# A change to a kernel

A Trainium2 kernel in raw Bass. Each change is traced through the code before it is run; then its result is given, and at the end why.

## The inputs

From the reference program:

~~~python
D_MODEL = 1024
BATCH = 1
SEQ = 256
DEPTH = 2
N_MIXERS = 2
N_GLA_LAYERS = (DEPTH + 1) // 2
N_ATTN_LAYERS = DEPTH // 2
GRID_W = 64
GLA_HEADS = 4
GLA_KEY_DIM = D_MODEL // 2
GLA_VAL_DIM = D_MODEL
GLA_DK = GLA_KEY_DIM // GLA_HEADS
GLA_DV = GLA_VAL_DIM // GLA_HEADS
GLA_GATE_RANK = 16
GLA_GATE_NORMALIZER = 16.0
GLA_CHUNK = 64
GLA_IN_DIM = 2 * GLA_KEY_DIM + 2 * GLA_VAL_DIM + 2 * GLA_GATE_RANK
ATTN_HEAD_DIM = 128
ATTN_Q_HEADS = D_MODEL // ATTN_HEAD_DIM
ATTN_KV_HEADS = 2
ATTN_GROUP = ATTN_Q_HEADS // ATTN_KV_HEADS
ATTN_QKV_DIM = (ATTN_Q_HEADS + 2 * ATTN_KV_HEADS) * ATTN_HEAD_DIM
QUERY_BLOCK = 128
ROPE_THETA = 10000.0
ROPE_PAIRS_PER_AXIS = ATTN_HEAD_DIM // 4
D_FF = 2816
CONV_WIDTH = 3
NORM_EPS = 1e-6
N_A = (DEPTH + 1) // 2
N_B = DEPTH // 2
WIDTH = 3 * D_MODEL // 2
LRU_HEADS = 12
LRU_BLOCK = WIDTH // LRU_HEADS
CONV_A = 4
CONV_B = 3
LRU_C = 8.0
_drawn_inputs = setup_inputs
def setup_inputs(seed=0):
    out = dict(first_inputs(seed))
    for name, value in second_inputs(seed + 1).items():
        if name != "x":
            out[name + "_2"] = value
    return out
def setup_inputs(seed=0):
    import zlib
    import numpy as np
    out = dict(_drawn_inputs(seed))
    spreads = {}
    factors = {'norm_mix': 3.498,
     'norm_ffn': 4.679,
     'gla_norm': 7.648,
     'attn_q_norm': 8.0,
     'attn_k_norm': 8.0,
     'ffn_b_conv': 4.774,
     'norm_g_2': 3.184,
     'a_conv_b_2': 9.587,
     'a_gate_b_2': 33.029,
     'final_g_2': 8.026}
    for name, (base, spread) in spreads.items():
        noise = np.random.default_rng([zlib.crc32(name.encode()), seed]).standard_normal(out[name].shape)
        drawn = base * np.exp(spread * noise) if base else spread * noise
        out[name] = __import__('jax').numpy.asarray(drawn.astype(out[name].dtype))
    for name, factor in factors.items():
        out[name] = (out[name] * factor).astype(out[name].dtype)
    return out
~~~

## The kernel

This version passes the check below. Parts that the changes do not touch are left out, as marked.

~~~python
import math
from contextlib import ExitStack
import numpy as np
import concourse.bass as bass
from concourse import mybir
P = 128
D = 1024
S = 256
T = S // P
KC = D // P
EPS = 1e-6
GLA_HEADS, GLA_DK, GLA_DV, GLA_RANK, CHUNK = 4, 128, 256, 16, 64
GLA_KEYS = GLA_HEADS * GLA_DK
GATE_NORM = 16.0
Q_HEADS, KV_HEADS, HD = 8, 2, 128
GROUP = Q_HEADS // KV_HEADS
D_FF = 2816
WIDTH = 1536
LRU_HEADS = WIDTH // P
# ... lines 20 to 22 left out
RING = 6
FFN_ITERS = D_FF // 256
LRU_ITERS = LRU_HEADS // 2
# ... lines 26 to 29 left out
U_KV = U_FFN[0] + FFN_UNITS
U_AQ, U_AO = U_KV + 2, U_KV + 6
# ... lines 32 to 41 left out
C_GB = C_FFN[1] + 8 * D_FF // P
C_LCONV = C_GB + 2 * GLA_HEADS
# ... lines 44 to 46 left out
N_PAR = C_SCONV + 3 * SC_ITERS
R_FINAL, R_QN, R_KN = 0, D, D + HD
N_ROW = R_KN + HD
def generations():
    g, f, first, full = 0, 0, {}, {}
    stages = [("norm_mix0", 4, 4), ("rank", 1, 1), ("q", 2, 0), ("k", 2, 0), ("z", 4, 4),
# ... lines 53 to 59 stand in the diff
    for name, banks, signals in stages:
        first[name], full[name] = g, f + 1
# ... lines 62 to 75 stand in the diff
        for kind, e in (("x", j), ("g", j), ("d", j - 2)):
            if 0 <= e < LRU_ITERS:
                units[kind, e] = u
                u += 1
    assert u == U_SC
# ... lines 81 to 89 stand in the diff
XN = {"mix0": 0, "gla": 2, "ffn0": 4, "mix1": 6, "ffn1": 8, "lru": 10, "sc": 12}
HH = {"mix0": 0, "turn": 4, "ffn0": 8, "mix1": 12, "heads": 16, "ffn1": 24, "lru": 28, "sc": 32}
N_CONSTS = 3
STEP_FFN = [0, FFN_ITERS]
STEP_LRU = 2 * FFN_ITERS
STEP_SC = STEP_LRU + LRU_ITERS
RMS = {"mix0": 0, "gla": 2, "ffn0": 4, "mix1": 6, "k": 8, "q": 9, "ffn1": 11, "lru": 13, "sc": 15, "final": 17}
SUMS = {"mix0": 0, "gla": 2, "ffn0": 4, "mix1": 6, "ffn1": 8, "lru": 10, "sc": 12, "final": 14}
class Chain:
    def __init__(self, eng, sem):
        self.eng, self.sem, self.n, self.per, self.i = eng, sem, 0, 0, 0
    def mark(self, ins):
        ins.then_inc(self.sem, 1)
        self.n += 1
    def wait(self):
        self.eng.wait_ge(self.sem, self.n + self.per * self.i)
# ... lines 106 to 110 left out
def two_block_kernel(nc, x_in, stream, par_in, row_in, wr_in, gup_in, gatew_in, rope_in, out):
    f32, f32r, u32 = mybir.dt.float32, mybir.dt.float32r, mybir.dt.uint32
    ALU, ACT, AX = mybir.AluOpType, mybir.ActivationFunctionType, mybir.AxisListType
    ctx = ExitStack()
    with ctx:
        def sem(name):
            return ctx.enter_context(nc.semaphore(name))
        top = (nc.sbuf_base + 63) // 64 * 64
        def put(name, shape, dt=f32, at=None):
            nonlocal top
            offset = top if at is None else at
            if at is None:
                top += (4 * int(np.prod(shape[1:])) + 31) // 32 * 32
            return nc.alloc_sbuf_tensor_at(name, shape, dt, offset=offset)
# ... lines 125 to 129 left out
        h_hi = put("h_hi", [P, KC, S], f32r)
        h_lo = put("h_lo", [P, KC, S], f32r)
        par = put("par", [P, N_PAR])
        row = put("row", [P, N_ROW])
        wr = put("wr", [P, KC, 2 * GLA_RANK])
        gup = put("gup", [2 * GLA_RANK, 2, GLA_KEYS])
        rope = put("rope", [P, T, 2, HD])
        ident = put("ident", [P, P])
        causal = put("causal", [P, T, P])
# ... lines 139 to 145 stand in the diff
        xn_at = top
        xn = put("xn", [P, T, D])
        a_hi = put("a_hi", [P, 2, 2, S], f32r)
        a_lo = put("a_lo", [P, 2, 2, S], f32r)
        stage_at = top
        gatew_at = nc.sbuf_usable_end // 64 * 64 - 4 * LRU_HEADS * 2 * P
        gatew = put("gatew", [P, LRU_HEADS, 2 * P], at=gatew_at)
        def stage(at, end, *buffers):
            made = []
            for name, shape in buffers:
                made.append(put(name, shape, at=at))
                at += (4 * int(np.prod(shape[1:])) + 31) // 32 * 32
            assert at <= end, (buffers[0][0], at - end)
            return made
        sbuf_end = nc.sbuf_usable_end
        v, qT, kT, la = stage(stage_at, sbuf_end, ("v", [P, T, D]), ("qT", [P, GLA_HEADS, S]),
                              ("kT", [P, GLA_HEADS, S]), ("la", [P, 2, GLA_HEADS, S]))
        wr_hi = put("wr_hi", [P, KC, 2 * GLA_RANK], f32r, at=stage_at)
        wr_lo = put("wr_lo", [P, KC, 2 * GLA_RANK], f32r, at=stage_at + 4 * KC * 2 * GLA_RANK)
        lt, = stage(xn_at, stage_at, ("lt", [P, 2, GLA_HEADS, S]))
        ep, en, ed, dd, qd, ki, kd, qt, kt = stage(
            xn_at, stage_at, *((n, [P, 2, S]) for n in ("ep", "en", "ed", "dd", "qd", "ki", "kd")),
# ... lines 168 to 177 stand in the diff
        pt = put("pt", [P, 2, T, S], at=xn_at)
        kn = put("kn", [P, T, KV_HEADS * HD], at=xn_at + 4 * D + 2 * D)
        pm = put("pm", [P, 2, T, S], at=xn_at + 4 * D)
        xc, gg, rg, ig, ug, iu = stage(stage_at, gatew_at, *((n, [P, 2, S]) for n in ("xc", "gg", "rg", "ig", "ug", "iu")))
        xb, sgate, su, aa = stage(xn_at, xn_at + 4 * T * D, *((n, [P, 2, S]) for n in ("xb", "sgate", "su", "aa")))
        yy, actl = ig, iu
        cgs, pp, ct, sgs, ys, acts = stage(stage_at, gatew_at, *((n, [P, S]) for n in ("cgs", "pp", "ct", "sgs", "ys", "acts")))
        ring = ctx.enter_context(nc.psum_tensor("ring", [P, 4, 512], f32))
        acc = ctx.enter_context(nc.psum_tensor("acc", [P, T, D], f32))
# ... lines 187 to 193 left out
        used = sem("used")
        filled = sem("filled")
        ring_free = sem("ring_free")
        acc_free = [sem(f"acc_free{t}") for t in range(T)]
        sumsq = sem("sumsq")
        head_sumsq = sem("head_sumsq")
        rms_ready = sem("rms_ready")
        xn_ready = sem("xn_ready")
        h_hi_ready = sem("h_hi_ready")
# ... lines 203 to 205 left out
        dd_ready, exps_ready, prod_ready = sem("dd_ready"), sem("exps_ready"), sem("prod_ready")
        v_ready, sg_ready = sem("v_ready"), sem("sg_ready")
        taps_ready = sem("taps_ready")
# ... lines 209 to 216 stand in the diff
        branch_free = sem("branch_free")
        conv_ready = sem("conv_ready")
        gate_free = sem("gate_free")
        branch_used = sem("branch_used")
        out_ready, out_stored = sem("out_ready"), sem("out_stored")
        act_own, dve_own, pool_own = sem("act_own"), sem("dve_own"), sem("pool_own")
        block = ctx.enter_context(nc.Block())
        @block.sync
        def _(sp):
# ... lines 226 to 230 left out
            sp.dma_start(par[:, :], par_in).then_inc(consts_loaded, 16)
            sp.dma_start(wr[:, :, :], wr_in.rearrange("p (c n) -> p c n", c=KC)).then_inc(consts_loaded, 16)
# ... lines 233 to 251 left out
                sp.dma_start(out[0, t * P:(t + 1) * P, :], xn[:, t, :]).then_inc(out_stored, 16)
            sp.wait_ge(out_stored, 16 * T)
        @block.gpsimd
# ... lines 255 to 261 stand in the diff
            own.wait()
            nc.gpsimd.affine_select(out=ident[:, :], in_=ident[:, :], compare_op=ALU.is_equal, fill=0.0,
                                    base=0, pattern=[[-1, P]], channel_multiplier=1).then_inc(made, 1)
# ... lines 265 to 270 left out
            def rms(first, n, width):
                own.mark(nc.gpsimd.tensor_scalar(mean[:, first:first + n], stat[:, first:first + n],
                                                 1.0 / width, EPS, ALU.mult, ALU.add))
                own.wait()
                nc.gpsimd.tensor_tensor(rstd[:, first:first + n], mean[:, first:first + n],
                                        power[:, first:first + n], ALU.pow).then_inc(rms_ready, 1)
# ... lines 277 to 288 left out
            pool.wait_ge(filled, FULL["norm_mix1"] + 3)
            pool.wait_ge(rows_loaded, 32)
            for n, r in ((0, R_QN), (1, R_KN)):
                def weight(a, m):
                    return row[:, a:a + m].unsqueeze(1).to_broadcast([P, T, m])
                half = HD // 2
                nc.gpsimd.tensor_tensor(tabs[:, n, 0, :, :], rope[:, :, 0, :], weight(r, HD), ALU.mult).then_inc(tables_ready, 1)
                nc.gpsimd.tensor_tensor(tabs[:, n, 1, :, 0:half], rope[:, :, 1, 0:half], weight(r + half, half),
                                        ALU.mult).then_inc(tables_ready, 1)
                nc.gpsimd.tensor_tensor(tabs[:, n, 1, :, half:HD], rope[:, :, 1, half:HD], weight(r, half),
                                        ALU.mult).then_inc(tables_ready, 1)
            pool.wait_ge(head_sumsq, 1)
            rms(16, T * KV_HEADS, HD)
# ... lines 302 to 314 stand in the diff
        def _(act):
            own = Chain(act, act_own)
            def split(u, i=0, half=False):
                n = UNIT // 2 if half else UNIT
                act.wait_ge(raw_loaded[u % RAW], 16 * (u // RAW + 1) + 16 * (RING // RAW) * i)
                if u >= RING:
                    act.wait_ge(used, u - RING + 1 + RING * i)
                nc.scalar.activation(w_hi[:, u % RING, 0:n], raw[:, u % RAW, 0:n], ACT.Copy).then_inc(hi_split, 1)
            def sums(t, name):
                if name != "mix0":
                    act.wait_ge(acc_free[t], FREED[name])
                nc.scalar.activation(xn[:, t, :], x[:, t, :], ACT.Square, accum_out=stat[:, t:t + 1]).then_inc(sumsq, 1)
            def turned(name):
                for b in range(4):
                    act.wait_ge(filled, FULL["norm_" + name] + b)
# ... lines 330 to 347 left out
            for d in range(2):
                for b in range(2):
                    g = GEN["z"] + 2 * d + b
                    act.wait_ge(filled, FULL["z"] + 2 * d + b)
                    for k in range(2):
                        h = 2 * b + k
                        c = C_GB + GLA_HEADS * d + h
                        last = nc.scalar.activation(lt[:, d, h, :], ring[:, g % 4, k * S:(k + 1) * S], ACT.Abs,
                                                    bias=par[:, c:c + 1])
# ... lines 357 to 396 left out
            def ffn(n):
                B, G, C, J = U_FFN[n], GEN[f"ffn{n}"], C_FFN[n], STEP_FFN[n]
# ... lines 399 to 431 left out
            act.wait_ge(ring_free, GEN["kv"] + 2)
            nc.scalar.activation(sq[:, 0:T * KV_HEADS * HD].rearrange("p (t n) -> p t n", t=T), kv[:, :, 0:KV_HEADS * HD],
                                 ACT.Square).then_inc(sq_ready, 1)
# ... lines 435 to 460 stand in the diff
            turned("ffn1")
            split(U_FFN[1] + 4)
# ... lines 463 to 466 left out
            for j in range(LRU_ITERS + 1):
                e, plan = j - 1, LRU_AHEAD[j]
                if j < LRU_ITERS:
                    act.wait_ge(used, LRU_UNIT["x", j] + 1)
                    if j:
                        act.wait_ge(conv_ready, j)
                    nc.scalar.activation(xb[:, :, :], ring[:, BRANCH_BANK, :].rearrange("p (k s) -> p k s", k=2),
                                         ACT.Copy).then_inc(branch_free, 1)
                if j:
                    for k in range(2):
                        act.wait_ge(filled, FULL["lru"] + 2 * e + k)
                        for r, buf in ((0, rg), (1, ig)):
                            c = C_LGB + 2 * (2 * e + k) + r
                            last = nc.scalar.activation(buf[:, k, :], ring[:, HEAD_BANK + k, r * S:(r + 1) * S],
                                                        ACT.Sigmoid, bias=par[:, c:c + 1])
                            own.mark(last) if r == 0 else last.then_inc(ri_ready, 1)
                    own.wait()
                    if e == 0:
                        act.wait_ge(sp4_ready, 1)
# ... lines 486 to 496 stand in the diff
                    act.wait_ge(branch_free, j + 1)
                    for k in range(2):
                        c = C_LCONV + 5 * (2 * j + k)
# ... lines 500 to 505 stand in the diff
                    nc.scalar.activation(sgate[:, :, :], ring[:, GATE_BANK, :].rearrange("p (k s) -> p k s", k=2),
                                         ACT.Sigmoid).then_inc(gate_ready, 1)
                for u in plan[1:2]:
                    split(u)
                if j:
                    act.wait_ge(act_ready, STEP_LRU + e + 1)
                    act.wait_ge(used, LRU_UNIT["d", e - 2] + 1 if e >= 2 else U_LRU)
                    nc.scalar.activation(a_hi[:, e % 2, :, :], actl[:, :, :], ACT.Copy).then_inc(a_hi_ready, 1)
# ... lines 514 to 519 left out
            def sc_step(e, i=0, splits=3):
                act.wait_ge(used, up_unit(U_SC, e, 0) + 1 + 6 * i)
                nc.scalar.activation(cgs[:, :], ring[:, (GEN["sc"] + 2 * e) % 4, 0:S], ACT.Copy).then_inc(cg_ready, 1)
                act.wait_ge(used, up_unit(U_SC, e, 1) + 1 + 6 * i)
                nc.scalar.activation(sgs[:, :], ring[:, (GEN["sc"] + 2 * e + 1) % 4, S:2 * S], ACT.Silu).then_inc(gate_ready, 1)
# ... lines 525 to 547 left out
        def _(dve):
            own = Chain(dve, dve_own)
            def split(u, i=0, half=False):
                n = UNIT // 2 if half else UNIT
                dve.wait_ge(hi_split, u + 1 + RING * i)
                nc.vector.tensor_tensor(w_lo[:, u % RING, 0:n], raw[:, u % RAW, 0:n], w_hi[:, u % RING, 0:n].bitcast(f32),
                                        ALU.subtract).then_inc(lo_split, 1)
# ... lines 555 to 575 left out
            def two(bank):
                return ring[:, bank % 4, :].rearrange("p (k s) -> p k s", k=2)
# ... lines 578 to 632 left out
            for d in range(2):
# ... lines 634 to 638 left out
                for h in range(GLA_HEADS):
                    order = slice(None) if d == 0 else slice(S - 1, None, -1)
# ... lines 641 to 688 left out
            for t in range(T):
                dve.wait_ge(rms_ready, RMS["gla"] + t + 1)
                for h in range(GLA_HEADS):
                    at = slice(h * GLA_DV, (h + 1) * GLA_DV)
# ... lines 693 to 700 left out
            def ffn(n):
                B, G, C, J = U_FFN[n], GEN[f"ffn{n}"], C_FFN[n], STEP_FFN[n]
                def conv(e, i, k):
                    dve.wait_ge(taps_ready, 2 * J + 2 * e + k + 1 + 4 * i)
                    bank = (G + 2 * e + k) % 4
                    for tap, out_at, in_at in ((0, slice(1, S), slice(0, S - 1)), (2, slice(0, S - 1), slice(1, S))):
                        for half in range(2):
                            c = C + 8 * (2 * e + k) + 4 * half + tap + 32 * i
                            lo = half * S
# ... lines 710 to 717 left out
                def step(e, i=0):
# ... lines 719 to 726 left out
                    nc.vector.tensor_tensor(a_lo[:, e % 2, :, :], actf[:, :, :], a_hi[:, e % 2, :, :].bitcast(f32),
                                            ALU.subtract).then_inc(a_lo_ready, 1)
# ... lines 729 to 742 left out
            split(U_KV + 5)
            dve.wait_ge(used, U_KV + 2)
# ... lines 745 to 759 stand in the diff
            dve.wait_ge(sq_ready, 1)
            nc.vector.tensor_reduce(out=stat[:, 16:16 + NK], in_=sq[:, 0:NK * HD].rearrange("p (g n) -> p g n", g=NK),
                                    axis=AX.X, op=ALU.add).then_inc(head_sumsq, 1)
            split(U_AO + 1)
            dve.wait_ge(rms_ready, RMS["k"] + 1)
            dve.wait_ge(tables_ready, 6)
            for t in range(T):
                scale = rstd[:, 16 + t * KV_HEADS:16 + (t + 1) * KV_HEADS].unsqueeze(2).to_broadcast([P, KV_HEADS, HD])
                own.mark(nc.vector.tensor_tensor(kn[:, t, :].rearrange("p (h n) -> p h n", h=KV_HEADS),
                                                 kv[:, t, 0:KV_HEADS * HD].rearrange("p (h n) -> p h n", h=KV_HEADS), scale, ALU.mult))
                own.wait()
# ... lines 771 to 817 stand in the diff
            turned("ffn1")
            split(U_FFN[1] + 4)
# ... lines 820 to 823 left out
            for j in range(LRU_ITERS + 1):
                e, plan = j - 1, LRU_AHEAD[j]
                if j:
                    dve.wait_ge(ri_ready, 2 * e + 2)
                    own.wait()
                    dve.wait_ge(conv_ready, e + 1)
# ... lines 830 to 835 stand in the diff
                                                            op0=ALU.add, op1=ALU.mult))
                    own.wait()
                    dve.wait_ge(sqrt_ready, e + 1)
                    own.mark(nc.vector.tensor_tensor(iu[:, :, :], su[:, :, :], iu[:, :, :], ALU.mult))
                    own.wait()
                    for k in range(2):
                        own.mark(nc.vector.tensor_tensor_scan(out=yy[:, k, :], data0=aa[:, k, :], data1=iu[:, k, :], initial=0.0,
                                                              op0=ALU.mult, op1=ALU.add))
# ... lines 844 to 862 stand in the diff
                    dve.wait_ge(gate_ready, STEP_LRU + j + 1)
                    nc.vector.tensor_tensor(gg[:, :, :], two(GATE_BANK), sgate[:, :, :], ALU.mult).then_inc(gate_free, 1)
                for u in plan[1:2]:
                    split(u)
                if j:
                    dve.wait_ge(a_hi_ready, STEP_LRU + e + 1)
                    nc.vector.tensor_tensor(a_lo[:, e % 2, :, :], actl[:, :, :], a_hi[:, e % 2, :, :].bitcast(f32),
                                            ALU.subtract).then_inc(a_lo_ready, 1)
# ... lines 871 to 876 left out
            def sc_step(e, i=0, splits=3):
                g = GEN["sc"] + 2 * e
                dve.wait_ge(cg_ready, e + 1 + 2 * i)
                nc.vector.tensor_tensor(pp[:, :], ring[:, g % 4, S:2 * S], cgs[:, :], ALU.mult).then_inc(ring_free, 1)
# ... lines 881 to 919 left out
        def _(pe):
            PARTS = ((0, 0), (0, 1), (1, 0))
            h_parts, w_parts, a_parts = (h_hi, h_lo), (w_hi, w_lo), (a_hi, a_lo)
            def ready(u, i=0):
                pe.wait_ge(lo_split, u + 1 + RING * i)
            def bank(g, i=0):
                if g >= 4:
                    pe.wait_ge(ring_free, g - 3 + 4 * i)
            def turn(name, g0, f_hook=None):
                for t in range(T):
                    pe.wait_ge(xn_ready, XN[name] + t + 1)
                    for kc in range(KC):
# ... lines 932 to 934 left out
                        lo = (kc % 2) * S + t * P
# ... lines 936 to 938 left out
            def wide(u, b, i=0, h_count=None, g=None, free=None):
# ... lines 940 to 945 left out
                for f in range(2):
                    for kc in range(KC):
                        if h_count is not None and f == 0 and kc % 2 == 0:
                            pe.wait_ge(ring_free, h_count + kc // 2 + 1)
                        for n, (a, c) in enumerate(PARTS):
                            lo = kc * 256 + f * P
# ... lines 952 to 969 left out
            def of_h(a, kc, t):
                return h_parts[a][:, kc, t * P:(t + 1) * P]
            def project(u0):
                for n in range(4):
                    tall(u0 + n, of_h, (2 * n, 2 * n + 1), first=n == 0, end=n == 3)
# ... lines 975 to 1004 left out
            def scores(h):
# ... lines 1006 to 1009 left out
                for t in range(T):
                    lo = t * P
# ... lines 1012 to 1031 left out
            for t in range(T):
                pe.wait_ge(sg_ready, t + 1)
                for h in range(GLA_HEADS):
                    if t == 0:
                        pe.wait_ge(ring_free, GEN["att"] + 2 * h + 2)
                    at = slice(h * GLA_DV, (h + 1) * GLA_DV)
                    far = (1 - t) * P
                    nc.tensor.matmul(acc[:, t, at], qT[:, h, t * P:(t + 1) * P], v[:, t, at], start=True, stop=False,
                                     skip_group_check=True)
# ... lines 1041 to 1047 left out
            def ffn(n):
                B, G, J = U_FFN[n], GEN[f"ffn{n}"], STEP_FFN[n]
# ... lines 1050 to 1068 left out
            for n in range(2):
                ready(U_KV + n)
                for j in range(4):
                    kc = 4 * n + j
                    if kc % 2 == 0:
                        pe.wait_ge(ring_free, GEN["norm_mix1"] + kc // 2 + 1)
                    for t in range(T):
                        g = GEN["kv"] + t
                        if kc == 0:
                            bank(g)
                        for m, (a, c) in enumerate(PARTS):
# ... lines 1080 to 1132 stand in the diff
            turn("lru", GEN["norm_lru"])
            pe.wait_ge(gatew_loaded, 16)
            for j in range(LRU_ITERS + 2):
                if j < LRU_ITERS:
                    first = GEN["norm_lru"] if j == 0 else None
                    wide(LRU_UNIT["x", j], BRANCH_BANK, h_count=first, free=(branch_free, j) if j else (ring_free, GEN["lru"]))
                if 1 <= j <= LRU_ITERS:
                    e = j - 1
                    pe.wait_ge(conv_ready, e + 1)
                    if e:
                        pe.wait_ge(ri_ready, 2 * e)
                    for k in range(2):
# ... lines 1145 to 1148 left out
                        last.then_inc(filled, 1)
# ... lines 1150 to 1245 left out
    both = np.stack([np.concatenate([cos, cos], axis=1), np.concatenate([-sin, sin], axis=1)], axis=1)
# ... lines 1247 to 1275 left out
~~~

## The check

Each version is built for the chip and then run in the instruction-level simulator with its race detector on. The run must end, and the outputs must be finite and agree with the reference within bounds. A version can fail by a data race, a semaphore race, a deadlock, NaN or inf, wrong values, a read of memory that it has not written, or a refusal by the build. The simulator fills memory that was never written with NaN and refuses most reads of bytes that still belong to an earlier tile.

## Change 1, to the kernel above

~~~diff
--- before.py
+++ after.py
@@ -53,7 +53,6 @@
               ("att", 2 * GLA_HEADS, 2 * GLA_HEADS), ("o", 0, T), ("norm_turn", 4, 4),
               ("norm_ffn0", 4, 4), ("ffn0", 2 * FFN_ITERS, 0),
               ("norm_mix1", 4, 4), ("kv", 2, 0), ("kT", 1, 1), ("qT", 4, 4),
-              ("heads", 3 * Q_HEADS, 3 * Q_HEADS),
               ("norm_ffn1", 4, 4), ("ffn1", 2 * FFN_ITERS, 0),
               ("norm_lru", 4, 4), ("lru", 0, 2 * LRU_ITERS),
               ("norm_sc", 4, 4), ("sc", 2 * SC_ITERS, 0)]
@@ -62,14 +61,6 @@
         g, f = g + banks, f + signals
     return first, full
 GEN, FULL = generations()
-def head_gens():
-    order, n = {}, 0
-    for h in range(Q_HEADS + 2):
-        for kind, head in (("s", h), ("p", h - 1), ("o", h - 2)):
-            if 0 <= head < Q_HEADS:
-                order[kind, head] = n
-                n += 1
-    return order
 def lru_plan():
     units, u = {}, U_LRU
     for j in range(LRU_ITERS + 2):
@@ -81,9 +72,10 @@
     return units
 def up_unit(base, e, k):
     return base + k if e == 0 else base + 3 * e - 1 + k
-HEAD_AT = head_gens()
 LRU_UNIT = lru_plan()
 BRANCH_BANK, GATE_BANK, HEAD_BANK = 0, 1, 2
+SCORE_BANKS = [GEN["qT"] % 4, (GEN["qT"] + 1) % 4]
+TURNED_BANK, OUT_BANK = (GEN["qT"] + 2) % 4, (GEN["qT"] + 3) % 4
 LRU_AHEAD = [[97, 98, 99], [100, 101], [102, 103, 104], [105, 106, 107], [108, 109, 110], [111, 112, 113], []]
 LRU_AHEAD = [[U_LRU - 92 + u for u in step] for step in LRU_AHEAD]
 FREED = {"ffn0": 1, "mix1": 2, "ao": 3, "ffn1": 4, "lru": 5, "sc": 6, "final": 7}
@@ -139,7 +131,6 @@
         chunk_on = put("chunk_on", [P, S])
         zeros = put("zeros", [P, 512], f32r)
         power = put("power", [P, 20])
-        root = put("root", [P, 2])
         rt = put("rt", [2 * GLA_RANK, S])
         stat, mean, rstd = (put(n, [P, 20]) for n in ("stat", "mean", "rstd"))
         sp4, sp8, lam_e, lam_s, lam_q, lam_p = (put(n, [P, LRU_HEADS]) for n in ("sp4", "sp8", "lam_e", "lam_s", "lam_q", "lam_p"))
@@ -168,10 +159,10 @@
             ("qt", [P, 2, P]), ("kt", [P, 2, P]))
         sg = put("sg", [P, T, D], at=h_at + 4 * KC * S)
         cacc, sgl, actf = stage(stage_at, gatew_at, ("cacc", [P, 2, 2, S]), ("sgl", [P, 2, S]), ("actf", [P, 2, S]))
-        qn, qr, kv, kr, kT2 = stage(
-            stage_at, sbuf_end, ("qn", [P, T, D]), ("qr", [P, T, D]), ("kv", [P, T, 2 * KV_HEADS * HD]),
-            ("kr", [P, T, KV_HEADS * HD]), ("kT2", [P, KV_HEADS, S]))
-        qT2 = put("qT2", [P, Q_HEADS, S], at=stage_at)
+        qT2, qr, kv, kr, kT2, pos, neg = stage(
+            stage_at, sbuf_end, ("qT2", [P, Q_HEADS, S]), ("qr", [P, T, D]), ("kv", [P, T, 2 * KV_HEADS * HD]),
+            ("kr", [P, T, KV_HEADS * HD]), ("kT2", [P, KV_HEADS, S]),
+            ("pos", [P, T, Q_HEADS]), ("neg", [P, T, Q_HEADS]))
         rtmp, tabs, nb, sm, mx = stage(xn_at + 4 * D, stage_at, ("rtmp", [P, D]), ("tabs", [P, 2, 2, T, HD]),
                                    ("nb", [P, 2, T]), ("sm", [P, 2, T]), ("mx", [P, 2, T]))
         sq = put("sq", [P, D], at=xn_at)
@@ -209,8 +200,15 @@
         gate_ready = sem("gate_ready")
         act_ready = sem("act_ready")
         a_hi_ready, a_lo_ready = sem("a_hi_ready"), sem("a_lo_ready")
+        q_tile = sem("q_tile")
         sq_ready, roped = sem("sq_ready"), sem("roped")
+        scale_ready = sem("scale_ready")
         nb_ready, exp_ready = sem("nb_ready"), sem("exp_ready")
+        scores_ready = sem("scores_ready")
+        probs_ready = sem("probs_ready")
+        probs_turned = sem("probs_turned")
+        pt_ready = sem("pt_ready")
+        o_ready, o_free = sem("o_ready"), sem("o_free")
         lam_ready, sp4_ready = sem("lam_ready"), sem("sp4_ready")
         ri_ready, tanh_ready, decay_ready, sqrt_ready = (sem(n) for n in ("ri_ready", "tanh_ready", "decay_ready", "sqrt_ready"))
         cg_ready = sem("cg_ready")
@@ -255,7 +253,6 @@
         def _(pool):
             own = Chain(pool, pool_own)
             own.mark(nc.gpsimd.memset(power[:, :], -0.5))
-            own.mark(nc.gpsimd.memset(root[:, :], 0.5))
             nc.gpsimd.memset(zeros[:, :].bitcast(f32), 0.0).then_inc(made, 1)
             for b in (ident, causal, chunk_on):
                 own.mark(nc.gpsimd.memset(b[:, :] if b is not causal else b[:, :, :], 1.0))
@@ -302,13 +299,13 @@
             for t in range(T):
                 pool.wait_ge(head_sumsq, t + 2)
                 rms(Q_HEADS * t, Q_HEADS, HD)
+                pool.wait_ge(rms_ready, RMS["q"] + t + 1)
+                for buf, sign in ((pos, 1), (neg, -1)):
+                    nc.gpsimd.tensor_scalar(buf[:, t, :], rstd[:, Q_HEADS * t:Q_HEADS * (t + 1)], sign * HD ** -0.5, None,
+                                            ALU.mult).then_inc(scale_ready, 1)
             rms_of_x("ffn1")
             pool.dma_start(gatew[:, :, :], gatew_in.rearrange("p (h n) -> p h n", h=LRU_HEADS)).then_inc(gatew_loaded, 16)
             rms_of_x("lru")
-            for e in range(LRU_ITERS):
-                pool.wait_ge(tanh_ready, 2 * e + 2)
-                nc.gpsimd.tensor_tensor(su[:, :, :], ug[:, :, :], root[:, 0:2].unsqueeze(2).to_broadcast([P, 2, S]),
-                                        ALU.pow).then_inc(sqrt_ready, 1)
             rms_of_x("sc")
             rms_of_x("final")
         @block.scalar
@@ -435,26 +432,36 @@
             split(U_AO)
             split(U_AO + 1)
             for t in range(T):
-                act.wait_ge(used, U_AQ + 4)
+                if t == 0:
+                    act.wait_ge(q_tile, 1)
+                else:
+                    act.wait_ge(used, U_AQ + 4)
                 act.wait_ge(head_sumsq, t + 1)
                 nc.scalar.activation(sq[:, :], acc[:, t, :], ACT.Square).then_inc(sq_ready, 1)
-            split(U_AO + 2)
-            split(U_AO + 3)
-            for h in range(Q_HEADS + 2):
+                if t == 0:
+                    split(U_AO + 2)
+                    split(U_AO + 3)
+            act.wait_ge(scale_ready, 2 * T)
+            for h in range(Q_HEADS + 3):
                 if h < Q_HEADS:
-                    g = GEN["heads"] + HEAD_AT["s", h]
                     act.wait_ge(nb_ready, h + 1)
+                    if h >= 2:
+                        act.wait_ge(probs_turned, h - 1)
                     for t in range(T):
-                        nc.scalar.activation(pm[:, h % 2, t, :], ring[:, g % 4, t * S:(t + 1) * S], ACT.Exp,
-                                             bias=nb[:, h % 2, t:t + 1], scale=HD ** -0.5,
+                        nc.scalar.activation(pm[:, h % 2, t, :], ring[:, SCORE_BANKS[h % 2], t * S:(t + 1) * S], ACT.Exp,
+                                             bias=nb[:, h % 2, t:t + 1], scale=pos[:, t, h:h + 1],
                                              accum_out=sm[:, h % 2, t:t + 1]).then_inc(exp_ready, 1)
-                if h >= 2:
-                    act.wait_ge(filled, FULL["heads"] + HEAD_AT["o", h - 2])
-                    g = GEN["heads"] + HEAD_AT["o", h - 2]
-                    nc.scalar.activation(h_hi[:, h - 2, :], ring[:, g % 4, 0:S], ACT.Copy).then_inc(h_hi_ready, 1)
-                if h in (2, 5):
-                    split(U_AO + 4 + h // 5)
-            for u in range(U_AO + 6, U_AO + 8):
+                e = h - 2
+                if 0 <= e < Q_HEADS:
+                    act.wait_ge(probs_turned, e + 1)
+                    nc.scalar.activation(pt[:, e % 2, :, :], ring[:, TURNED_BANK, :].rearrange("p (k s) -> p k s", k=2),
+                                         ACT.Copy).then_inc(pt_ready, 1)
+                e = h - 3
+                if e >= 0:
+                    act.wait_ge(o_ready, e + 1)
+                    nc.scalar.activation(h_hi[:, e, :], ring[:, OUT_BANK, (e % 2) * S:(e % 2 + 1) * S],
+                                         ACT.Copy).then_inc(h_hi_ready, 1)
+            for u in range(U_AO + 4, U_AO + 8):
                 split(u)
             for t in range(T):
                 sums(t, "ffn1")
@@ -486,11 +493,6 @@
                     for k in range(2):
                         h = 2 * e + k
                         nc.scalar.activation(ug[:, k, :], rg[:, k, :], ACT.Tanh, scale=sp4[:, h:h + 1]).then_inc(tanh_ready, 1)
-                    for k in range(2):
-                        h = 2 * e + k
-                        nc.scalar.activation(aa[:, k, :], rg[:, k, :], ACT.Exp, scale=sp8[:, h:h + 1]).then_inc(decay_ready, 1)
-                for u in plan[:1]:
-                    split(u)
                 if j < LRU_ITERS:
                     if j:
                         act.wait_ge(branch_used, j)
@@ -500,6 +502,15 @@
                         last = nc.scalar.activation(xc[:, k, :], xb[:, k, :], ACT.Identity,
                                                     scale=par[:, c + 3:c + 4], bias=par[:, c + 4:c + 5])
                     last.then_inc(taps_ready, 1)
+                if j:
+                    for k in range(2):
+                        h = 2 * e + k
+                        nc.scalar.activation(aa[:, k, :], rg[:, k, :], ACT.Exp, scale=sp8[:, h:h + 1]).then_inc(decay_ready, 1)
+                    act.wait_ge(tanh_ready, 2 * e + 2)
+                    nc.scalar.activation(su[:, :, :], ug[:, :, :], ACT.Sqrt).then_inc(sqrt_ready, 1)
+                for u in plan[:1]:
+                    split(u)
+                if j < LRU_ITERS:
                     act.wait_ge(used, LRU_UNIT["g", j] + 1)
                     if j:
                         act.wait_ge(gate_free, j)
@@ -745,15 +756,20 @@
             for t in range(T):
                 nc.vector.tensor_copy(kv[:, t, :], ring[:, (GEN["kv"] + t) % 4, :]).then_inc(ring_free, 1)
             split(U_AO)
-            def rotate(o, a, tmp, heads, n, t):
+            def rotate(o, a, tmp, heads, n, t, freed=None):
                 half = HD // 2
                 view = a.rearrange("p (h a n) -> p h a n", h=heads, a=2)
                 own.mark(nc.vector.tensor_tensor(o.rearrange("p (h n) -> p h n", h=heads), a.rearrange("p (h n) -> p h n", h=heads),
                                                  tabs[:, n, 0, t, :].unsqueeze(1).to_broadcast([P, heads, HD]), ALU.mult))
                 for side in range(2):
-                    own.mark(nc.vector.tensor_tensor(
+                    last = nc.vector.tensor_tensor(
                         tmp.rearrange("p (h a n) -> p h a n", h=heads, a=2)[:, :, side, :], view[:, :, 1 - side, :],
-                        tabs[:, n, 1, t, side * half:(side + 1) * half].unsqueeze(1).to_broadcast([P, heads, half]), ALU.mult))
+                        tabs[:, n, 1, t, side * half:(side + 1) * half].unsqueeze(1).to_broadcast([P, heads, half]), ALU.mult)
+                    if side == 1 and freed is not None:
+                        last.then_inc(freed, 1)
+                        dve.wait_ge(freed, FREED["ao"])
+                    else:
+                        own.mark(last)
                 own.wait()
                 return nc.vector.tensor_tensor(o, o, tmp, ALU.add)
             NK = T * KV_HEADS
@@ -771,47 +787,44 @@
                 rotate(kr[:, t, :], kn[:, t, :], rtmp[:, t * 256:t * 256 + KV_HEADS * HD], KV_HEADS, 1, t).then_inc(roped, 1)
             dve.wait_ge(roped, T)
             for t in range(T):
+                if t == 0:
+                    dve.wait_ge(q_tile, 1)
+                else:
+                    dve.wait_ge(used, U_AQ + 4)
+                rotate(qr[:, t, :], acc[:, t, :], rtmp[:, :], Q_HEADS, 0, t, freed=acc_free[t]).then_inc(roped, 1)
                 dve.wait_ge(sq_ready, t + 2)
                 nc.vector.tensor_reduce(out=stat[:, t * Q_HEADS:(t + 1) * Q_HEADS],
                                         in_=sq[:, :].rearrange("p (g n) -> p g n", g=Q_HEADS), axis=AX.X, op=ALU.add).then_inc(head_sumsq, 1)
-                dve.wait_ge(rms_ready, RMS["q"] + t + 1)
-                scale = rstd[:, t * Q_HEADS:(t + 1) * Q_HEADS].unsqueeze(2).to_broadcast([P, Q_HEADS, HD])
-                nc.vector.tensor_tensor(qn[:, t, :].rearrange("p (h n) -> p h n", h=Q_HEADS),
-                                        acc[:, t, :].rearrange("p (h n) -> p h n", h=Q_HEADS), scale, ALU.mult).then_inc(acc_free[t], 1)
-                dve.wait_ge(acc_free[t], FREED["ao"])
-                rotate(qr[:, t, :], qn[:, t, :], rtmp[:, :], Q_HEADS, 0, t).then_inc(roped, 1)
                 dve.wait_ge(roped, T + t + 1)
-            dve.wait_ge(filled, FULL["kT"])
-            nc.vector.tensor_copy(kT2[:, :, :], two(GEN["kT"])).then_inc(ring_free, 1)
+                if t == 0:
+                    split(U_AO + 2)
+                    dve.wait_ge(filled, FULL["kT"])
+                    nc.vector.tensor_copy(kT2[:, :, :], two(GEN["kT"])).then_inc(ring_free, 1)
             for b in range(4):
                 dve.wait_ge(filled, FULL["qT"] + b)
                 nc.vector.tensor_copy(qT2[:, 2 * b:2 * b + 2, :], two(GEN["qT"] + b)).then_inc(ring_free, 1)
-            split(U_AO + 2)
-            split(U_AO + 3)
-            for h in range(Q_HEADS + 2):
+            dve.wait_ge(scale_ready, 2 * T)
+            for h in range(Q_HEADS + 3):
                 if h < Q_HEADS:
-                    at = HEAD_AT["s", h]
-                    dve.wait_ge(filled, FULL["heads"] + at)
-                    own.mark(nc.vector.reduce_max(mx[:, h % 2, :], two(GEN["heads"] + at), AX.X))
+                    dve.wait_ge(scores_ready, h + 1)
+                    if h >= 2:
+                        dve.wait_ge(probs_ready, h - 1)
+                    own.mark(nc.vector.reduce_max(mx[:, h % 2, :], two(SCORE_BANKS[h % 2]), AX.X))
                     own.wait()
-                    nc.vector.tensor_scalar(nb[:, h % 2, :], mx[:, h % 2, :], -HD ** -0.5, None, ALU.mult).then_inc(nb_ready, 1)
-                    dve.wait_ge(exp_ready, 2 * h + 2)
-                    own.mark(nc.vector.reciprocal(mx[:, h % 2, :], sm[:, h % 2, :]))
+                    nc.vector.tensor_tensor(nb[:, h % 2, :], mx[:, h % 2, :], neg[:, :, h], ALU.mult).then_inc(nb_ready, 1)
+                e = h - 1
+                if 0 <= e < Q_HEADS:
+                    dve.wait_ge(exp_ready, 2 * e + 2)
+                    own.mark(nc.vector.reciprocal(mx[:, e % 2, :], sm[:, e % 2, :]))
                     own.wait()
-                    nc.vector.tensor_tensor(pm[:, h % 2, :, :], pm[:, h % 2, :, :], mx[:, h % 2, :].unsqueeze(2).to_broadcast([P, T, S]),
-                                            ALU.mult).then_inc(ring_free, 1)
-                if 1 <= h <= Q_HEADS:
-                    at = HEAD_AT["p", h - 1]
-                    dve.wait_ge(filled, FULL["heads"] + at)
-                    nc.vector.tensor_copy(pt[:, (h - 1) % 2, :, :], two(GEN["heads"] + at)).then_inc(ring_free, 1)
-                if h >= 2:
-                    at = HEAD_AT["o", h - 2]
-                    dve.wait_ge(h_hi_ready, HH["heads"] + h - 1)
-                    nc.vector.tensor_tensor(h_lo[:, h - 2, :], ring[:, (GEN["heads"] + at) % 4, 0:S], h_hi[:, h - 2, :].bitcast(f32),
-                                            ALU.subtract).then_inc(ring_free, 1)
-                if h in (2, 5):
-                    split(U_AO + 4 + h // 5)
-            for u in range(U_AO + 6, U_AO + 8):
+                    nc.vector.tensor_tensor(pm[:, e % 2, :, :], pm[:, e % 2, :, :], mx[:, e % 2, :].unsqueeze(2).to_broadcast([P, T, S]),
+                                            ALU.mult).then_inc(probs_ready, 1)
+                e = h - 3
+                if e >= 0:
+                    dve.wait_ge(h_hi_ready, HH["heads"] + e + 1)
+                    nc.vector.tensor_tensor(h_lo[:, e, :], ring[:, OUT_BANK, (e % 2) * S:(e % 2 + 1) * S], h_hi[:, e, :].bitcast(f32),
+                                            ALU.subtract).then_inc(o_free, 1)
+            for u in range(U_AO + 3, U_AO + 8):
                 split(u)
             residual(3, U_AO + 4)
             normed("ffn1")
@@ -830,6 +843,20 @@
                     if e:
                         dve.wait_ge(a_lo_ready, STEP_LRU + e)
                     nc.vector.tensor_tensor(iu[:, :, :], ig[:, :, :], xc[:, :, :], ALU.mult).then_inc(branch_used, 1)
+                if j < LRU_ITERS:
+                    dve.wait_ge(taps_ready, 2 * STEP_LRU + j + 1)
+                    for back in (1, 2, 3):
+                        for k in range(2):
+                            c = C_LCONV + 5 * (2 * j + k) + 3 - back
+                            last = nc.vector.scalar_tensor_tensor(
+                                out=xc[:, k, back:S], in0=xb[:, k, 0:S - back], scalar=par[:, c:c + 1],
+                                in1=xc[:, k, back:S], op0=ALU.mult, op1=ALU.add)
+                            if (back, k) != (3, 1):
+                                own.mark(last)
+                        if back < 3:
+                            own.wait()
+                    last.then_inc(conv_ready, 1)
+                if j:
                     dve.wait_ge(branch_used, e + 1)
                     dve.wait_ge(decay_ready, 2 * e + 2)
                     own.mark(nc.vector.scalar_tensor_tensor(out=iu[:, :, :], in0=aa[:, :, :], scalar=1.0, in1=iu[:, :, :],
@@ -844,19 +871,6 @@
                     own.wait()
                     dve.wait_ge(gate_free, e + 1)
                     nc.vector.tensor_tensor(actl[:, :, :], yy[:, :, :], gg[:, :, :], ALU.mult).then_inc(act_ready, 1)
-                if j < LRU_ITERS:
-                    dve.wait_ge(taps_ready, 2 * STEP_LRU + j + 1)
-                    for back in (1, 2, 3):
-                        for k in range(2):
-                            c = C_LCONV + 5 * (2 * j + k) + 3 - back
-                            last = nc.vector.scalar_tensor_tensor(
-                                out=xc[:, k, back:S], in0=xb[:, k, 0:S - back], scalar=par[:, c:c + 1],
-                                in1=xc[:, k, back:S], op0=ALU.mult, op1=ALU.add)
-                            if (back, k) != (3, 1):
-                                own.mark(last)
-                        if back < 3:
-                            own.wait()
-                    last.then_inc(conv_ready, 1)
                 for u in plan[:1]:
                     split(u)
                 if j < LRU_ITERS:
@@ -1080,53 +1094,76 @@
                             last = nc.tensor.matmul(ring[:, g % 4, :], of_h(a, kc, t), w_parts[c][:, (U_KV + n) % RING, j * 512:(j + 1) * 512],
                                                     start=kc == 0 and m == 0, stop=kc == KC - 1 and m == 2, skip_group_check=True)
                 last.then_inc(used, 1)
-            project(U_AQ)
-            def turn_heads(rows, heads, g0):
-                for h in range(heads):
-                    g = g0 + h // 2
-                    if h % 2 == 0:
+            for t in range(T):
+                for n in range(4):
+                    ready(U_AQ + n)
+                    for j in range(2):
+                        kc = 2 * n + j
+                        for half in range(2):
+                            for m, (a, c) in enumerate(PARTS):
+                                last = nc.tensor.matmul(acc[:, t, half * 512:(half + 1) * 512], of_h(a, kc, t),
+                                                        w_parts[c][:, (U_AQ + n) % RING, j * D + half * 512:j * D + (half + 1) * 512],
+                                                        start=kc == 0 and m == 0, stop=kc == KC - 1 and m == 2, skip_group_check=True)
+                    if t == 0 and n == 3:
+                        last.then_inc(q_tile, 1)
+                    if t == 1:
+                        last.then_inc(used, 1)
+                    if (t, n) == (1, 0):
+                        pe.wait_ge(roped, T)
+                        bank(GEN["kT"])
+                        for h in range(KV_HEADS):
+                            for tile in range(T):
+                                lo = h * S + tile * P
+                                last = nc.tensor.transpose(ring[:, GEN["kT"] % 4, lo:lo + P], kr[:, tile, h * HD:(h + 1) * HD], ident[:, :])
+                        last.then_inc(filled, 1)
+            for t in range(T):
+                pe.wait_ge(roped, T + t + 1)
+                for h in range(Q_HEADS):
+                    g = GEN["qT"] + h // 2
+                    if t == 0 and h % 2 == 0:
                         bank(g)
-                    for t in range(T):
-                        lo = (h % 2) * S + t * P
-                        last = nc.tensor.transpose(ring[:, g % 4, lo:lo + P], rows[:, t, h * HD:(h + 1) * HD], ident[:, :])
-                    if h % 2 == 1:
+                    lo = (h % 2) * S + t * P
+                    last = nc.tensor.transpose(ring[:, g % 4, lo:lo + P], qr[:, t, h * HD:(h + 1) * HD], ident[:, :])
+                    if t == T - 1 and h % 2 == 1:
                         last.then_inc(filled, 1)
-            pe.wait_ge(roped, T)
-            turn_heads(kr, KV_HEADS, GEN["kT"])
-            pe.wait_ge(roped, 2 * T)
-            turn_heads(qr, Q_HEADS, GEN["qT"])
-            for h in range(Q_HEADS + 2):
+            for h in range(Q_HEADS + 3):
                 if h < Q_HEADS:
-                    g = GEN["heads"] + HEAD_AT["s", h]
-                    bank(g)
+                    if h < 2:
+                        pe.wait_ge(ring_free, GEN["qT"] + h + 1)
+                    else:
+                        pe.wait_ge(exp_ready, 2 * h - 2)
                     if h % 2 == 0:
                         pe.wait_ge(ring_free, GEN["qT"] + h // 2 + 1)
                     for t in range(T):
-                        last = nc.tensor.matmul(ring[:, g % 4, t * S:(t + 1) * S], qT2[:, h, t * P:(t + 1) * P], kT2[:, h // GROUP, :],
-                                                start=True, stop=True, skip_group_check=True)
-                    last.then_inc(filled, 1)
-                if 1 <= h <= Q_HEADS:
-                    g = GEN["heads"] + HEAD_AT["p", h - 1]
-                    bank(g)
-                    pe.wait_ge(ring_free, GEN["heads"] + HEAD_AT["s", h - 1] + 1)
+                        last = nc.tensor.matmul(ring[:, SCORE_BANKS[h % 2], t * S:(t + 1) * S], qT2[:, h, t * P:(t + 1) * P],
+                                                kT2[:, h // GROUP, :], start=True, stop=True, skip_group_check=True)
+                    last.then_inc(scores_ready, 1)
+                e = h - 2
+                if 0 <= e < Q_HEADS:
+                    pe.wait_ge(probs_ready, e + 1)
+                    if e == 0:
+                        pe.wait_ge(ring_free, GEN["qT"] + 4)
+                    else:
+                        pe.wait_ge(pt_ready, e)
                     for t in range(T):
                         for kc in range(T):
                             lo = kc * S + t * P
-                            last = nc.tensor.transpose(ring[:, g % 4, lo:lo + P], pm[:, (h - 1) % 2, t, kc * P:(kc + 1) * P], ident[:, :])
-                    last.then_inc(filled, 1)
-                if h >= 2:
-                    g = GEN["heads"] + HEAD_AT["o", h - 2]
-                    bank(g)
-                    pe.wait_ge(ring_free, GEN["heads"] + HEAD_AT["p", h - 2] + 1)
-                    first_v = KV_HEADS * HD + (h - 2) // GROUP * HD
+                            last = nc.tensor.transpose(ring[:, TURNED_BANK, lo:lo + P], pm[:, e % 2, t, kc * P:(kc + 1) * P], ident[:, :])
+                    last.then_inc(probs_turned, 1)
+                e = h - 3
+                if e >= 0:
+                    pe.wait_ge(pt_ready, e + 1)
+                    if e >= 2:
+                        pe.wait_ge(o_free, e - 1)
+                    first_v = KV_HEADS * HD + e // GROUP * HD
                     for kc in range(T):
-                        last = nc.tensor.matmul(ring[:, g % 4, 0:S], kv[:, kc, first_v:first_v + HD], pt[:, h % 2, kc, :],
-                                                start=kc == 0, stop=kc == T - 1, skip_group_check=True)
-                    last.then_inc(filled, 1)
+                        last = nc.tensor.matmul(ring[:, OUT_BANK, (e % 2) * S:(e % 2 + 1) * S], kv[:, kc, first_v:first_v + HD],
+                                                pt[:, e % 2, kc, :], start=kc == 0, stop=kc == T - 1, skip_group_check=True)
+                    last.then_inc(o_ready, 1)
             for t in range(T):
                 pe.wait_ge(acc_free[t], FREED["ao"])
             for n in range(4):
-                pe.wait_ge(ring_free, GEN["heads"] + HEAD_AT["o", 2 * n + 1] + 1)
+                pe.wait_ge(o_free, 2 * n + 2)
                 tall(U_AO + n, of_h, (2 * n, 2 * n + 1), first=n == 0, end=n == 3, layer_ends=n == 3)
             turn("ffn1", GEN["norm_ffn1"])
             ffn(1)
~~~

### Trace

1. Hunks in order.
- The "heads" stage (24 banks, 24 signals) leaves GEN/FULL; `head_gens` goes; `SCORE_BANKS`, `TURNED_BANK` and `OUT_BANK` are fixed.
- `root` goes. `qn` goes, `qT2` gets its own place, and `pos` and `neg` are added after `kT2`.
- New semaphores: q_tile, scale_ready, scores_ready, probs_ready, probs_turned, pt_ready, o_ready, o_free.
- Pool computes pos/neg and loses the LRU square root.
- ScalarE: q squares start per tile, the head loop runs three deep, and LRU gets `Sqrt` into `su`.
- VectorE: `rotate` reads `acc` directly, the head loop is skewed, and the LRU conv moves ahead of the scan.
- TensorE: q is projected per tile with kT inside, and the head loop is rewritten.

2. Generations. 24 is a multiple of 4, so every later `g % 4` keeps its bank. The old heads' increments of `filled` and `ring_free` go too, so both counts still agree with FULL and GEN. With G = GEN["norm_mix1"]: kv is G+4 and G+5, kT is G+6, qT is G+7..G+10. `turn("ffn1")` has `bank` waits that now pass early, but TensorE has already waited `o_free` 8, which follows the last exp, pt copy and h_lo. Consistent.

3. Space. The stage was 8192+8192+4096+2048+2048 = 24576 bytes and is now 24704, while `root` gives back 32. Net growth is 96 bytes. The total cannot be formed, since large buffers are left out. If gatew overlaps pos/neg, its DMA follows `rms_of_x("ffn1")`, after the heads. No fault visible.

4. Weights. U_AQ = U_KV+2 and U_AO = U_KV+6. ScalarE's split of U_AO+2 needs `used` >= U_AQ+1, posted by TensorE at (t,n) = (1,0). That point follows q_tile and precedes the kT wait on `roped` 2, which depends only on k work. VectorE splits U_AO+2 in t=0, then 3..7 after the heads; `tall` of U_AO+3 gets it there. U_AO+6 needs `used` U_AO+1, from `tall` n=0, whose `o_free` 2 is long posted. No cycle.

5. Does the new q projection write `acc` without an acc_free wait? The h it reads came through `turn` of mix1 after the mix1 residual, and the kv loop waits every `ring_free` of norm_mix1. Closed by `pe.wait_ge(ring_free, GEN["norm_mix1"] + kc // 2 + 1)`.

6. Who reads `acc[:, 0, :]` now? ScalarE, t=0: `act.wait_ge(q_tile, 1)`, `act.wait_ge(head_sumsq, 1)`, then Square. VectorE, t=0: `dve.wait_ge(q_tile, 1)`, then `rotate(qr[:, t, :], acc[:, t, :], ...)`, and only afterwards `dve.wait_ge(sq_ready, t + 2)`. Formerly sq_ready came ahead of VectorE's acc read. Does anything else order the two? head_sumsq 1 is the k statistic, posted earlier; `acc_free[t]` is not awaited by the Square. Nothing does. acc[:,0,:] is 4096 bytes, two banks, all 128 partitions. The Trainium skill, on PSUM, states that two engines in one bank and quadrant at once raise a collision, ScalarE read with VectorE read included. At t=1 both wait `used` U_AQ+4; ScalarE also needs head_sumsq 2, which VectorE posts after rotating tile 0, but VectorE's t=1 rotate again does not wait for the Square. The same exposure.

7. Query scaling. `rms_ready` is 9 after k, then 10 and 11; Pool waits 10 and 11 before reading rstd. Four scale_ready increments meet 2*T. `nb = mx * neg` and exp scale `pos` give rstd·HD^-0.5 times score, with positive rstd, so the maximum stays right. `pos[:, t, h:h+1]` is a legal per-partition scale. `sq` is reused at t=1 only after head_sumsq 2.

8. Head loop, scores. PE h=0,1 wait qT copies; h=2 waits exp_ready 2, h=7 waits 12: each is the exp of head h-2. VectorE h=2 waits probs_ready 1 before overwriting mx[0] and nb[0]. ScalarE h=2 waits probs_turned 1 before rewriting pm[0]. Trips: PE h=2 turns head 0 after probs_ready 1 (VectorE h=1, exp_ready 2); ScalarE h=2 copies pt[0]; PE h=3 multiplies head 0. At h=10 only o of head 7 remains. The counts end at 8 (`exp_ready` at 16), and the trips show no deadlock. pt[e%2] is rewritten after the o_ready wait of head e-2.

9. OUT_BANK. TensorE writes half `(e % 2) * S`, waiting pt_ready e+1 and, for e >= 2, `pe.wait_ge(o_free, e - 1)`. Take e=1: it needs pt_ready 2. ScalarE at h=3 posts pt_ready 2 and right after reads OUT_BANK half 0 for head 0. TensorE at h=4 then writes half 1, while ScalarE's copy and VectorE's h_lo subtraction read half 0. o_free is not awaited for e=1. For e=3 it waits o_free 2 (heads 0 and 1), while head 2 in half 0 may still be read. Different bytes, but 256 fp32 are 1 KiB and both halves lie in one 2 KiB bank over all partitions. The PSUM page says a different address in the same bank and quadrant still collides. A second unordered bank access, a write against a read. `start=True` for e=1 clears only bits, and head 0's group is finished, so no data are lost.

10. Other bank sharing. SCORE_BANKS are read by VectorE, then by ScalarE after nb_ready; TURNED_BANK is rewritten after pt_ready. kT's bank is reused by qT3 only after the kT copy. These are ordered.

11. LRU. ScalarE writes ug, waits tanh_ready 2e+2, takes Sqrt to su; VectorE waits sqrt_ready e+1. The former input had to be non-negative for pow. xc of step j is written after branch_used j, posted after VectorE's `iu = ig*xc`, and after gate matmuls of e filled their banks. Conv of j then waits taps_ready, which does not depend on the scan. aa and su are rewritten only after act_ready of the previous step. No cycle, no stale read.

12. Forecast. Arithmetic, counts and lifetimes hold. The faults are the unordered ScalarE and VectorE reads of the acc banks, met first, and TensorE's writes into OUT_BANK while its other half is being read. Both are bank conflicts that no semaphore orders; whether the detector judges by bank or by byte remains the doubt. A bank conflict is the likeliest result; failing that, the version passes.

Verdict before the run: it fails with a data race (chance of passing: 45 in 100).

### Result

The version failed with a data race.

~~~text
PsumBankConflict: PSUM bank conflict (core 0): DVE READ(acc) and the earlier Activation READ(acc) both use PSUM bank 4, partitions 0-31, and nothing orders them: the earlier instruction is Activation instruction #202 and engine DVE is only synchronized with Activation instructions through #201.
Prior Instruction I-715 : ACT Activation wait:S[head_sumsq]>=1 out=[dt.float32@sq_111_set:[[1024, 128], [1, 1024]]] in=[dt.float32@acc_set:[[2048, 128], [1, 1024]], 0, 1, 0] func=ActivationFunctionType.Square  update:S[sq_ready]++1
Current Instruction I-1958 : DVE TensorTensor wait:S[q_tile]>=1 out=[dt.float32@qr_100_set:[[2048, 128], [1, 1024]]] in=[dt.float32@acc_set:[[2048, 128], [1, 1024]], dt.float32@tabs_107_set:[[1024, 128], [0, 8], [1, 128]]] op=AluOpType.mult  update:S[dve_own]++1
~~~

## Trying a fix

Step 6 found this: Activation #202 is tile 0's Square, the DVE TensorTensor is `rotate`'s first multiply, both in bank 4, ordered only through #201. The moved `sq_ready` wait must precede `rotate`. Step 9's OUT_BANK slip is mended too, with `o_free` awaited for the previous head.

~~~diff
--- before.py
+++ after.py
@@ -792,6 +792,6 @@
                 else:
                     dve.wait_ge(used, U_AQ + 4)
+                dve.wait_ge(sq_ready, t + 2)
                 rotate(qr[:, t, :], acc[:, t, :], rtmp[:, :], Q_HEADS, 0, t, freed=acc_free[t]).then_inc(roped, 1)
-                dve.wait_ge(sq_ready, t + 2)
                 nc.vector.tensor_reduce(out=stat[:, t * Q_HEADS:(t + 1) * Q_HEADS],
                                         in_=sq[:, :].rearrange("p (g n) -> p g n", g=Q_HEADS), axis=AX.X, op=ALU.add).then_inc(head_sumsq, 1)
@@ -1154,6 +1154,6 @@
                 if e >= 0:
                     pe.wait_ge(pt_ready, e + 1)
-                    if e >= 2:
-                        pe.wait_ge(o_free, e - 1)
+                    if e >= 1:
+                        pe.wait_ge(o_free, e)
                     first_v = KV_HEADS * HD + e // GROUP * HD
                     for kc in range(T):
~~~

Each Square now precedes the rotation of its tile; it needs only earlier `head_sumsq` posts, so no cycle arises. `o_free` e comes from VectorE at h = e+2, needing TensorE's work only through h = e+2, while TensorE waits at h = e+3. This also orders ScalarE's next OUT_BANK read after VectorE's. Counts and space stay as they are. A later conflict in the reordered LRU or in left-out lines remains the main doubt. Chance of passing: 84 in 100.

The patched version failed with a data race.

~~~text
RaceCondition: Single-core race (core 0)
WRITE(gg_116) without proper synchronization with prior op READ(gg_116) which is DVE instruction #595, but this WRITE is only synchronized with DVE instructions through #594.
Prior Instruction I-2387 : DVE TensorTensor wait:S[gate_free]>=1 out=[dt.float32@iu_120_set:[[512, 128], [1, 512]]] in=[dt.float32@ig_118_set:[[512, 128], [1, 512]], dt.float32@gg_116_set:[[512, 128], [1, 512]]] op=AluOpType.mult  update:S[act_ready]++1
Current Instruction I-2391 : DVE TensorTensor wait:S[gate_ready]>=24 out=[dt.float32@gg_116_set:[[512, 128], [1, 512]]] in=[dt.float32@ring_set+512:[[2048, 128], [1, 512]], dt.float32@sgate_122_set:[[512, 128], [1, 512]]] op=AluOpType.mult  update:S[gate_free]++1
~~~

### A second try, on top of the first

The first fault is gone: no `acc` or `OUT_BANK` conflict shows, and the run reached the LRU, where change 1 hid another. Prior DVE #595 (I-2387, posting `act_ready`) reads `gg`; current I-2391 overwrites `gg`, synchronized with DVE only through #594. Its wait `gate_ready` >= 24 is STEP_LRU + j + 1 = 22 + 1 + 1, so j = 1, e = 0. ScalarE posts that before awaiting this step's `act_ready`, so it orders nothing. Formerly the convolution stood between the two, and its `own.wait()` calls, after later marked operations, covered the read. Moving it ahead of the scan removed that cover. The overwrite must await the completed read: `act_ready` at STEP_LRU + j, the count ScalarE awaits as STEP_LRU + e + 1. Waiting just before the write keeps the convolution early.

~~~diff
--- before.py
+++ after.py
@@ -875,4 +875,5 @@
                     split(u)
                 if j < LRU_ITERS:
+                    dve.wait_ge(act_ready, STEP_LRU + j)
                     dve.wait_ge(gate_ready, STEP_LRU + j + 1)
                     nc.vector.tensor_tensor(gg[:, :, :], two(GATE_BANK), sgate[:, :, :], ALU.mult).then_inc(gate_free, 1)
~~~

The new wait counts VectorE's own earlier multiply, so it cannot deadlock; at j = 0 the 22 feed-forward posts already meet it. The other moved buffers hold: `branch_used` reaches the convolution through `taps_ready`, and `act_ready` guards `aa`, `su`, `ug` and `rg` across steps. No count or space changes. What remains is a hidden hazard at the end of the LRU or in left-out lines, or the values of `Sqrt`. Chance of passing: 86 in 100.

The patched version passed the check.

The pass, in the simulator and not on a chip, bears out the `sq_ready` order and the `act_ready` wait: neither fault is reported again. `rotate`'s `acc` reads no longer overlap that tile's Square. The `o_free` hunk, tested by no run alone, also gives up overlapping an output matmul with the previous head's evacuation. At j = 0 the new wait is superfluous; "the 22 feed-forward posts" rests on left-out lines.

## Why change 1 failed

The Trainium skill's PSUM page makes ScalarE and VectorE reads collide in one bank and quadrant, so reads need an order too; the `sq_ready` wait, ahead of the `qn` multiply, gave it. On a chip overlapping reads raise error 1004 and mostly return wrong data. The second rule is the detector's: a same-engine overwrite on VectorE needs a wait or an explicit drain covering the earlier read; the convolution's `own.wait()` calls gave that wait. Harm on a chip there is not shown, so the `act_ready` wait may do no more than meet the check.

The trace in hindsight. The forecast of a data race was right, and step 6 decided it. Step 11, closing with "No cycle, no stale read", overlooked the overwrite of `gg`, so step 12's "lifetimes hold" fell too: the first try's run failed there once the `acc` conflict was gone. Step 9's `OUT_BANK` fault is likely real by the same bank rule, but it was mended before any run could show it. Step 12's doubt is settled in part: the message judges by bank, but these bytes coincide, so disjoint halves stay untested. Step 3 rests partly on left-out buffers.

To carry over. When a read of PSUM is rewired or moved ahead of a wait, recheck which wait kept it apart from another engine's access to the same bank and quadrant; ScalarE and VectorE reads there need an order too. When a block is moved, recheck which later overwrites its waits had covered.
